# A change to a kernel

A Trainium2 kernel in raw Bass. Each change is traced through the code before it is run; then its result is given, and at the end why.

## The inputs

From the reference program:

~~~python
D_MODEL = 1024
BATCH = 1
SEQ = 256
DEPTH = 2
N_META = 16
RWKV_HEAD_DIM = 64
RWKV_WIDTH = D_MODEL // 4
RWKV_HEADS = RWKV_WIDTH // RWKV_HEAD_DIM
DECAY_LORA = 32
AAA_LORA = 32
GATE_LORA = 64
DIFF_QK_DIM = 64
DIFF_V_DIM = 2 * DIFF_QK_DIM
DIFF_WIDTH = D_MODEL // 2
DIFF_HEADS = DIFF_WIDTH // DIFF_V_DIM
CONV_WIDTH = D_MODEL - RWKV_WIDTH - DIFF_WIDTH
CONV_K = 3
ROPE_THETA = 500000.0
ROPE_DIM = DIFF_QK_DIM // 4
Q_BLOCK = 128
D_FF = 2816
N_EXPERTS = 8
TOP_K = 2
MOE_BLOCK = 256
N_DENSE = (DEPTH + 1) // 2
N_MOE = DEPTH // 2
NORM_EPS = 1e-6
RWKV_GN_EPS = 64e-5
SUBLN_EPS = 1e-5
NEG_INF = -1e30
RWKV_COLS = 3 * RWKV_WIDTH + DECAY_LORA + AAA_LORA + GATE_LORA
DIFF_COLS = 2 * DIFF_HEADS * 2 * DIFF_QK_DIM + DIFF_HEADS * DIFF_V_DIM
CONV_COLS = 3 * CONV_WIDTH
IN_COLS = RWKV_COLS + DIFF_COLS + CONV_COLS
kernel_name = "hymba_rwkv7_diffattn_shortconv_moe"
~~~

The reference program's inputs, by name, type and shape:

~~~text
x: float32 [1, 256, 1024]
meta_tokens: float32 [16, 1024]
mix_norm_g: float32 [2, 1024]
w_in: float32 [2, 1024, 3200]
tm_mu: float32 [2, 896]
tm_w0: float32 [2, 256]
tm_w_decay_up: float32 [2, 32, 256]
tm_a0: float32 [2, 256]
tm_w_a_up: float32 [2, 32, 256]
tm_w_g_up: float32 [2, 64, 256]
tm_k_k: float32 [2, 256]
tm_k_a: float32 [2, 256]
tm_r_k: float32 [2, 4, 64]
tm_gn_g: float32 [2, 256]
tm_gn_b: float32 [2, 256]
da_q_norm_g: float32 [2, 64]
da_k_norm_g: float32 [2, 64]
da_lambda_q1: float32 [2, 64]
da_lambda_k1: float32 [2, 64]
da_lambda_q2: float32 [2, 64]
da_lambda_k2: float32 [2, 64]
da_subln_g: float32 [2, 128]
sc_conv_w: float32 [2, 3, 256]
w_out: float32 [2, 1024, 1024]
ffn_norm_g: float32 [2, 1024]
ffn_w_gate: float32 [1, 1024, 2816]
ffn_w_up: float32 [1, 1024, 2816]
ffn_w_down: float32 [1, 2816, 1024]
router_w: float32 [1, 1024, 8]
moe_w_gate: float32 [1, 8, 1024, 2816]
moe_w_up: float32 [1, 8, 1024, 2816]
moe_w_down: float32 [1, 8, 2816, 1024]
~~~

## The kernel

This version passes the check below. Parts that the changes do not touch are left out, as marked.

~~~python
import math
from collections import namedtuple
from contextlib import ExitStack
import numpy as np
import concourse.bass as bass
from concourse import mybir
F32 = mybir.dt.float32
F32R = mybir.dt.float32r
I32 = mybir.dt.int32
U32 = mybir.dt.uint32
ALU = mybir.AluOpType
ACT = mybir.ActivationFunctionType
AXX = mybir.AxisListType.X
P = 128
D = 1024
DC = D // P
SEQ = 256
# ... lines 18 to 22 left out
DEPTH = 2
# ... lines 24 to 28 left out
NE = 8
TOPK = 2
IN_COLS = 3200
NCH = IN_COLS // P
RWKV_CH, Q_CH, K_CH, V_CH, BG_CH, CG_CH, U_CH = 0, 7, 11, 15, 19, 21, 23
LAM_INIT = [0.8 - 0.6 * math.exp(-0.3 * i) for i in range(DEPTH)]
NORM_EPS, GN_EPS, SUB_EPS = 1e-6, 64e-5, 1e-5
CH = 32
NCHUNK = -(-T // CH)
E_HALF = math.exp(-0.5)
CAP = 96
MAXO = (SEQ * TOPK) // CAP
NIT = NE + MAXO + 1
# ... lines 42 to 47 stand in the diff
PIECE = 2 * P
ROWS = 48
(MIXG, FFNG, MU, W0, A0, KK, KA, RK, GNG, GNB, QG, KG, SUBG, CONV, LAMQ, LAMK) = (
    0, 8, 16, 23, 25, 27, 29, 31, 33, 35, 37, 38, 39, 40, 46, 47)
FIRSTS = (MIXG, FFNG, MU, W0, A0, KK, KA, RK, GNG, GNB, QG, KG, SUBG, CONV, LAMQ, LAMK, ROWS)
def column(l, k):
    g = max(i for i, first in enumerate(FIRSTS) if first <= k)
    return DEPTH * FIRSTS[g] + (FIRSTS[g + 1] - FIRSTS[g]) * l + k - FIRSTS[g]
CONSTS = ["ident", "ones", "blk", "rope", "m16t", "m16", "moff", "m32s", "m32i", "causal", "tri"]
WIDE = ["cos", "sin", "reset", "iota"]
def constants():
    r = np.arange(P)
    a, b = r[:, None], r[None, :]
    c = {
        "ident": a == b,
        "ones": np.ones((P, P)),
# ... lines 64 to 80 left out
    cos, sin = np.ones((P, T), np.float32), np.zeros((P, T), np.float32)
# ... lines 82 to 85 left out
    iota = np.broadcast_to(np.arange(CAP * -(-SEQ // CAP)), (P, CAP * -(-SEQ // CAP)))
    parts = [np.asarray(c[n], np.float32) for n in CONSTS] + [cos, sin, reset, iota]
    return np.ascontiguousarray(np.concatenate([np.asarray(x, np.float32) for x in parts], axis=1))
def build(nc, A, out):
    ctx = ExitStack()
    with ctx:
        def sb(name, shape, dt=F32):
            return ctx.enter_context(nc.sbuf_tensor(name, shape, dt))
        def sems(*names):
            return namedtuple("Semaphores", names)(*(ctx.enter_context(nc.semaphore(n)) for n in names))
        ps = ctx.enter_context(nc.psum_tensor("ps", [P, 8, 512], F32))
        hT = sb("hT", [P, DC, T])
        hnT = sb("hnT", [P, DC, T])
        ring_small = sb("ring_small", [P, SMALL_RING, SLOT])
# ... lines 100 to 102 left out
        wide = CAP * -(-SEQ // CAP)
        cst = sb("cst", [P, P * len(CONSTS) + 3 * T + wide])
        C = namedtuple("Tables", CONSTS)(*(cst[:, P * k:P * k + P] for k in range(len(CONSTS))))
        o = P * len(CONSTS)
        cosT, sinT, resetT = (cst[:, o + k * T:o + (k + 1) * T] for k in range(3))
        iotaT = cst[:, o + 3 * T:o + 3 * T + wide]
# ... lines 109 to 112 left out
        router = sb("router", [P, DC, NE])
        ARENA = 33216
        arena_at = nc.sbuf_base
        arena = sb("arena", [P, ARENA])
        used = [0]
        def carve(*shape):
            n = int(np.prod(shape))
            v = arena[:, used[0]:used[0] + n]
            used[0] += n
            assert used[0] <= ARENA, used[0]
            if len(shape) == 1:
                return v
            names = "abcd"[:len(shape)]
            return v.rearrange(f"p ({' '.join(names)}) -> p {' '.join(names)}",
                               **{n: s for n, s in zip(names, shape)})
        def carve_parts(name, *shape):
            o = -(-used[0] // 8) * 8
            used[0] = o
            carve(int(np.prod(shape)))
            return nc.alloc_sbuf_tensor_at(name, [P, *shape], F32R, offset=arena_at + 4 * o)
        projT = carve(NCH, T + 2)
        sqT = carve(DC, T)
        used[0] = o_at = -(-used[0] // 8) * 8
        oT = carve(DC, T)
        hxT = carve(7, T)
        lora = carve(T)
        lora_w = carve(RW)
        eT, cumT, PtT, AtT, KtT, KhT, aT, gT, kkT, bT, BtT, RtT, bonusT, kks = (carve(2, T) for _ in range(14))
        cvT = kks
        tok_at = used[0]
        tokAV = carve(3, 2, 256)
        tokBK = carve(2, 2, 256)
        mark = used[0]
        m16, mt16, moff, m2, mt2, ntm, qm = (carve(4, P) for _ in range(7))
        rbm, rkm = ([carve(4, P), carve(4, P), carve(4, TILES[2][1])] for _ in range(2))
        wT = carve(2, T)
        nv = carve(256)
        zTok = carve(3, 256)
        uTok = carve(3, 256)
        stT = carve(NCHUNK, 2, NR)
        pst = carve(2, NR)
# ... lines 154 to 160 left out
        used[0] = mark
        xTok = carve(3, D)
        used[0] = o_at
        xp_hi = carve_parts("xp_hi", DC, T)
        used[0] = tok_at
        xp_lo = carve_parts("xp_lo", DC, T)
        assert used[0] <= mark
        used[0] = mark
        wp_hi, wp_lo = carve_parts("wp_hi", IN_PARTS, SLOT), carve_parts("wp_lo", IN_PARTS, SLOT)
        used[0] = 0
        big = carve(BIG_RING - SMALL_RING, SLOT)
        w_hi = carve_parts("w_hi", PARTS, SLOT)
        mark = used[0]
        low_at = used[0] = ARENA - PARTS * SLOT
        w_lo = carve_parts("w_lo", PARTS, SLOT)
        used[0] = mark
        xd_hi, xd_lo = carve_parts("xd_hi", DC, T), carve_parts("xd_lo", DC, T)
        hd_hi, hd_lo = carve_parts("hd_hi", FC, T), carve_parts("hd_lo", FC, T)
        sgd = carve(2, 2, T)
        assert used[0] <= low_at
        hmd = sgd
        used[0] = mark
        xm_hi, xm_lo = carve_parts("xm_hi", DC, CAP), carve_parts("xm_lo", DC, CAP)
        hm_hi, hm_lo = carve_parts("hm_hi", FC, CAP), carve_parts("hm_lo", FC, CAP)
        y_hi, y_lo = carve_parts("y_hi", D), carve_parts("y_lo", D)
        ohT = carve_parts("ohT", SEQ)
        sgm = carve(2, PIECE)
        hmTok = carve(2, PIECE)
        hnTok = carve(NT, D)
        oneh = carve(NT, CAP)
        gsel = carve(NT, 1)
        gslot = carve(1)
        lgS, sel, posx, gates, oh1, oh2, top8 = (carve(NT, NE) for _ in range(7))
# ... lines 194 to 199 stand in the diff
        fsum = sb("fsum", [1, 2, NIT])
# ... lines 201 to 207 stand in the diff
        def rows_piece(w, r0):
            return w[r0:r0 + PIECE, :].rearrange("(c p) n -> p c n", p=P)
        def mixer_loads(l):
            for n0 in range(0, IN_COLS, PIECE):
                n = min(PIECE, IN_COLS - n0)
                yield cols_piece(w_in[l], n0, n), DC * n
            for n0 in range(0, D, PIECE):
                yield cols_piece(w_out[l], n0, PIECE), SLOT
        def ffn_loads(g, u, d):
            for s in range(FF // PIECE):
                yield cols_piece(g, s * PIECE, PIECE), SLOT
                yield cols_piece(u, s * PIECE, PIECE), SLOT
            for s in range(FF // PIECE):
# ... lines 221 to 227 stand in the diff
            if k < MIXN:
                s = k % SMALL_RING
            elif k < MIXN + FFNN:
                s = (k - MIXN + MIXN % SMALL_RING) % BIG_RING
            else:
                s = (k - STATIC + SMALL_RING) % SMALL_RING
            slot_of.append(s)
            prior.append(last[s])
# ... lines 236 to 245 stand in the diff
            "x_mm", "h_ready", "sq_ready", "nsum_mm", "root_ready", "kk_max", "rs_ready", "hn_ready",
            "proj_mm", "proj_act", "proj_dve",
            "shift_d", "hx_ready", "lora_act", "lora_sig", "lora_mm", "lora_out",
            "decay_ready", "exp_ready", "kk_sq", "kk_mm", "bonus_pre", "bonus_mm", "til_ready",
            "tok_mm", "tok_ready", "mat_mm", "mat_ev", "lvl_mm", "lvl_act", "lvl_dve", "q1_ready",
            "wt_mm", "wt_act", "nv_ready",
            "u_mm", "u_ready", "st_mm", "st_ready", "y_mm", "y_sb",
            "gn_mm", "gn_cent", "gn_sq", "gn_root", "gn_inv", "oa_ready", "oc_ready",
            "qk_sq", "qk_mm", "qg_ready", "qcos_ready", "rot_mm", "rot_read", "qk_ready",
            "vt_mm", "vt_ready", "lam_prod", "lam_mm", "lam_exp",
            "sc_mm", "mx_ready", "p_ready", "pd_ready", "pt_mm", "pt_ready", "o_mm", "o_sb", "osq_ready",
            "ob_mm", "ob_root", "ob_inv", "ob_ready", "wout_mm",
# ... lines 258 to 261 left out
            "hntok_mm", "hntok_ready", "lg_mm", "gap_ready", "gap_exp", "sel_ready", "pos_mm", "table_ready",
# ... lines 263 to 266 left out
        def freed(k):
            if MIXN <= k < MIXN + FFNN:
                return S.lo_ready, k - MIXN + 1
            l, q = (0, k) if k < MIXN else (1, k - MIXN - FFNN)
            n_in = -(-IN_COLS // PIECE)
            if q < n_in:
                return S.wp_lo_ready, n_in * l + q + 1
            return S.wout_mm, DC * l + 2 * (q - n_in) + 2
        block = ctx.enter_context(nc.Block())
        def vc(l, k, n=1):
            return vcol[:, column(l, k):column(l, k) + n]
        def bc(ap, n):
            return ap.unsqueeze(1).broadcast_to([ap.shape[0], n, ap.shape[1]])
        def tail(ap, n):
            return ap.unsqueeze(len(ap.shape)).broadcast_to(list(ap.shape) + [n])
# ... lines 282 to 311 left out
        def _(sp):
            sp.dma_start(cst[:], A["consts"]).then_inc(S.consts_in, 16)
            sp.dma_start(xTok[0:META, 0, :], A["meta_tokens"]).then_inc(S.x_in, 16)
            sp.dma_start(xTok[META:P, 0, :], A["x"][0, 0:P - META, :]).then_inc(S.x_in, 16)
            sp.dma_start(xTok[:, 1, :], A["x"][0, P - META:2 * P - META, :]).then_inc(S.x_in, 16)
            sp.dma_start(xTok[0:META, 2, :], A["x"][0, 2 * P - META:SEQ, :]).then_inc(S.x_in, 16)
            sp.wait_ge(S.params_act, 16 * len(tall))
            sp.wait_ge(S.params_pool, 16 * len(halves))
            k = 0
            for stage in (mixer_loads(0),
                          ffn_loads(A["ffn_w_gate"][0], A["ffn_w_up"][0], A["ffn_w_down"][0]),
                          mixer_loads(1)):
                for src, width in stage:
                    s = slot_of[k]
                    if prior[k] is not None:
                        sp.wait_ge(*freed(prior[k]))
                    if MIXN <= k < MIXN + FFNN and SMALL_RING <= s:
                        sp.wait_ge(S.h_ready, 2 * DC)
                    dst = slot(s)[:, 0:width].rearrange("p (c n) -> p c n", c=src.shape[1])
                    sp.dma_start(dst, src).then_inc(loaded[s], 16)
                    k += 1
            def item_loads(i, expert, first, end):
                pieces = list(ffn_loads(*(A[n][0, expert] for n in ("moe_w_gate", "moe_w_up", "moe_w_down"))))
                for j in range(first, end):
                    src = pieces[j][0]
# ... lines 337 to 346 stand in the diff
                item_loads(i, i, SMALL_RING, FFNN)
                item_loads(i + 1, i + 1, 0, PARTS)
            sp.wait_ge(S.table_ready, 1)
            n_items = sp.value_load(ntab[0:1, 0:1], min_val=NE, max_val=NE + MAXO)
            with sp.Fori(NE - 1, n_items) as i:
                expert = sp.value_load(tab[0:1, 0, bass.ds(i, 1)], min_val=0, max_val=NE - 1)
                item_loads(i, expert, PARTS, FFNN)
                expert = sp.value_load(tab[0:1, 0, bass.ds(i + 1, 1)], min_val=0, max_val=NE - 1)
                item_loads(i + 1, expert, 0, PARTS)
            for i, (t0, n) in enumerate(OUT_TILES):
                sp.wait_ge(S.out_act, i + 1)
                sp.wait_ge(S.out_dve, i + 1)
                sp.dma_start(out[0, t0 - META:t0 - META + n, :], hnTok[0:n, i, :]).then_inc(S.out_stored, 16)
            sp.wait_ge(S.out_stored, 16 * NT)
        @block.gpsimd
        def _(pool):
            done = [0]
            def step(ins):
                done[0] += 1
                ins.then_inc(S.pool_chain, 1)
                pool.wait_ge(S.pool_chain, done[0])
            def qk_cosine(l, k):
                pool.wait_ge(S.qg_ready, 8 * l + 4 * k + 4)
                pool.tensor_tensor(cur(Q_CH + 4 * k, 4), hnT[:, 4 * k:4 * k + 4, :], bc(cosT, 4),
                                   ALU.mult).then_inc(S.qcos_ready, 1)
            for first, half, src in halves:
                row = DEPTH * first
                pool.dma_start(vrow[row:row + DEPTH, 64 * half:64 * half + 64], src).then_inc(S.params_pool, 16)
            for k, eps in enumerate((NORM_EPS, GN_EPS, SUB_EPS)):
                pool.memset(epsT[:, k:k + 1], eps).then_inc(S.eps_set, 1)
            for l in range(DEPTH):
# ... lines 378 to 388 left out
                for j in range(3):
# ... lines 390 to 394 left out
                    if j:
                        step(pool.tensor_tensor(oT[:, 6:8, :], oT[:, 6:8, :], cvT, ALU.add))
# ... lines 397 to 399 left out
        def _(act):
            for first, src in tall:
                row = DEPTH * first
                act.dma_start(vrow[row:row + src.shape[0], :], src).then_inc(S.params_act, 16)
# ... lines 404 to 415 left out
            def inverse_root(dst, tmp, src, scale, eps, logged, done, k):
                bias = {} if eps is None else {"bias": epsT[:, eps:eps + 1]}
                act.activation(tmp, src, ACT.Ln, scale=scale, **bias).then_inc(logged, 1)
                act.wait_ge(logged, k)
                act.activation(dst, tmp, ACT.Exp, scale=-0.5).then_inc(done, 1)
# ... lines 421 to 426 left out
            def in_high(l, q):
                k, n = (MIXN + FFNN) * l + q, min(PIECE, IN_COLS - PIECE * q)
                act.wait_ge(loaded[slot_of[k]], 16 * load_value[k])
                if q >= IN_PARTS:
                    act.wait_ge(S.proj_mm, NCH * l + 2 * (q - IN_PARTS) + 2)
                act.activation(wp_hi[:, q % IN_PARTS, 0:DC * n], slot(slot_of[k])[:, 0:DC * n],
# ... lines 433 to 438 left out
            def rwkv_lora_out(l):
                act.wait_ge(S.vhalf_ready, DEPTH)
                for k, dst in ((0, eT), (1, aT)):
                    act.wait_ge(S.lora_mm, 3 * l + k + 1)
                    for p in range(2):
                        act.activation(dst[:, p, :], ps[:, 2 + 2 * k + p, 0:T], ACT.Tanh, scale=0.5,
# ... lines 445 to 453 left out
            def rwkv_tok(l):
                k = 0
                for i, (t0, n) in enumerate(TILES):
                    for bank, dst in ((4, tokAV), (5, tokBK))[:2 if i < 2 else 1]:
                        k += 1
                        act.wait_ge(S.tok_mm, 5 * l + k)
                        act.activation(dst[0:n, i], ps[0:n, bank, :].rearrange("p (a b) -> p a b", a=2),
                                       ACT.Copy).then_inc(S.tok_ready, 1)
            def rwkv_levels(l, i):
# ... lines 463 to 465 left out
                def copy(dst, bank, need):
                    act.wait_ge(S.lvl_mm, at + need)
                    act.activation(dst[0:n, :, 0:n], ps[0:n, bank, :].rearrange("p (h t) -> p h t", h=4)[:, :, 0:n],
# ... lines 469 to 554 left out
            def output(l, h):
                act.wait_ge(S.o_mm, 4 * l + h + 1)
                act.activation(oat[:, h, :], ps[:, 3, 0:T], ACT.Copy).then_inc(S.o_sb, 1)
                act.wait_ge(S.o_sb, 4 * l + h + 1)
                act.activation(sqT[:, h, :], oat[:, h, :], ACT.Square).then_inc(S.osq_ready, 1)
            def high(g, slot_no, value, parts):
                act.wait_ge(loaded[slot_no], value)
                if parts is not None:
                    act.wait_ge(S.parts_used, parts)
                act.activation(w_hi[:, g % PARTS, :], slot(slot_no), ACT.Copy).then_inc(S.hi_ready, 1)
            def dense_high(j):
# ... lines 566 to 573 stand in the diff
                if l:
                    act.wait_ge(S.h_ready, DC * (2 * l + 1))
                squares(2 * l)
                in_high(l, 0)
                norm_root(2 * l)
                act.dma_start(lora_w[0:32, :], A["tm_w_decay_up"][l]).then_inc(S.lora_w_in, 16)
                act.dma_start(lora_w[32:64, :], A["tm_w_a_up"][l]).then_inc(S.lora_w_in, 16)
                act.dma_start(lora_w[64:128, :], A["tm_w_g_up"][l]).then_inc(S.lora_w_in, 16)
                for c in range(DC):
                    act.wait_ge(S.hn_ready, 2 * DC * l + c + 1)
                    act.activation(xp_hi[:, c, :], hnT[:, c, :], ACT.Copy).then_inc(S.xp_hi_ready, 1)
# ... lines 585 to 606 left out
                if l == 0:
# ... lines 608 to 614 left out
                    for j in range(FFNN):
                        s = j // 2
                        if j % 2 and s < FC // 2:
# ... lines 618 to 621 left out
                            act.activation(sgd[:, s % 2], ps[:, b:b + 2, 0:T], ACT.Silu).then_inc(S.silu_ready, 1)
                        if j + PARTS < FFNN:
                            dense_high(j + PARTS)
# ... lines 625 to 640 left out
            for j in range(1, PARTS):
                item_high(0, j)
            def gathered_high(i):
                for half in range(2):
                    act.wait_ge(S.gather_mm, 2 * i + (half + 1))
                    act.activation(xm_hi[:, 4 * half:4 * half + 4, :],
                                   ps[:, 4 + half, 0:4 * CAP].rearrange("p (c t) -> p c t", c=4),
                                   ACT.Copy).then_inc(S.xm_hi_ready, 1)
            def slots_turned(i):
                act.wait_ge(S.oht_mm, i + 1)
# ... lines 651 to 659 stand in the diff
                    if j + PARTS < FFNN:
                        item_high(i, j + PARTS)
                    elif j < FFNN - 1:
                        item_high(i + 1, j + PARTS - FFNN)
                    if j % 2 and s < FC // 2:
                        act.wait_ge(S.parts_used, i * FFNN + (FFNN + j + 1))
                        if s >= 2:
                            act.wait_ge(S.mhid_prod, i * (FC // 2) + (s - 1))
                        act.activation(sgm[0:CAP, s % 2, :], ps[0:CAP, s % 2, 0:PIECE],
                                       ACT.Silu).then_inc(S.msilu_ready, 1)
                    if j % 2 and 1 <= s <= FC // 2:
                        act.wait_ge(S.ht_mm, i * (FC // 2) + s)
                        act.activation(hm_hi[:, 2 * s - 2:2 * s, :],
                                       ps[:, 4 + (s - 1) % 2, 0:2 * CAP].rearrange("p (c t) -> p c t", c=2),
                                       ACT.Copy).then_inc(S.hm_hi_ready, 1)
                act.wait_ge(S.parts_used, i * FFNN + 2 * FFNN)
                for z in range(2):
                    act.activation(y_hi[0:CAP, 512 * z:512 * z + 512], ps[0:CAP, 6 + z, :], ACT.Copy,
                                   scale=gslot[0:CAP, :]).then_inc(S.y_hi_ready, 1)
                item_high(i + 1, PARTS - 1)
# ... lines 680 to 686 left out
        def _(dve):
            done = [0]
            def step(ins):
                done[0] += 1
                ins.then_inc(S.dve_chain, 1)
                dve.wait_ge(S.dve_chain, done[0])
# ... lines 693 to 700 left out
            def in_low(l, q):
                k, n = (MIXN + FFNN) * l + q, min(PIECE, IN_COLS - PIECE * q)
                dve.wait_ge(S.wp_hi_ready, (NCH // 2 + 1) * l + q + 1)
                dve.tensor_tensor(wp_lo[:, q % IN_PARTS, 0:DC * n], slot(slot_of[k])[:, 0:DC * n],
                                  wp_hi[:, q % IN_PARTS, 0:DC * n], ALU.subtract).then_inc(S.wp_lo_ready, 1)
            def hx(l, c):
                dve.scalar_tensor_tensor(out=hxT[:, c, :], in0=sqT[:, c, :], scalar=vc(l, MU + c),
                                         in1=cur(c)[:, 0, :], op0=ALU.mult, op1=ALU.add).then_inc(S.hx_ready, 1)
            R, K, V = hxT[:, 0:2, :], hxT[:, 2:4, :], hxT[:, 4:6, :]
            def prep(l, n):
# ... lines 711 to 713 left out
                if n == 7:
# ... lines 715 to 717 left out
                    dve.tensor_scalar(lora[64:128, :], lora[64:128, :], 0.5, 0.5, ALU.mult,
                                      ALU.add).then_inc(S.lora_sig, 1)
# ... lines 720 to 722 left out
                if n == 11:
                    dve.wait_ge(S.lora_out, 5 * l + 4)
                    step(dve.tensor_scalar(eT, eT, 0.5 * E_HALF, 0.5 * E_HALF, ALU.mult, ALU.add))
                    step(dve.tensor_scalar(aT, aT, 0.5, 0.5, ALU.mult, ALU.add))
                    for p in range(2):
                        step(dve.tensor_tensor_scan(cumT[:, p, :], resetT, eT[:, p, :], 0.0, ALU.mult, ALU.add))
# ... lines 729 to 739 left out
                if n == 15:
                    for p in range(2):
                        step(dve.tensor_scalar(bT[:, p, :], aT[:, p, :], -1.0, vc(l, KA + p), ALU.add, ALU.mult))
                    step(dve.scalar_tensor_tensor(out=K, in0=bT, scalar=1.0, in1=K, op0=ALU.add, op1=ALU.mult))
# ... lines 744 to 772 left out
            def masked(dst, bank, mask, n):
                for q in range(2):
                    ins = dve.tensor_tensor(dst[0:n, q::2, 0:n],
                                            ps[0:n, bank + q, 0:256].rearrange("p (a t) -> p a t", a=2)[:, :, 0:n],
                                            bc(mask[0:n, 0:n], 2), ALU.mult)
                ins.then_inc(S.mat_ev, 1)
            def matrices(l, i):
# ... lines 780 to 782 left out
                def half(k):
                    dst, mask = ((ntm, C.m32s), (rbm[i], C.m32i), (rkm[i], C.m32i))[k // 2]
                    dve.wait_ge(S.mat_mm, at + 3 + k)
                    dve.tensor_tensor(dst[0:n, k % 2::2, 0:n],
                                      ps[0:n, 7, 0:256].rearrange("p (a t) -> p a t", a=2)[:, :, 0:n],
                                      bc(mask[0:n, 0:n], 2), ALU.mult).then_inc(S.mat_ev, 1)
                dve.wait_ge(S.mat_mm, at + 1)
                masked(mt16, 4, C.m16t, n)
                dve.wait_ge(S.mat_mm, at + 2)
                masked(m16, 6, C.m16, n)
                masked(moff, 6, C.moff, n)
                yield
                dve.wait_ge(S.mat_ev, (3 + HALVES) * g + 1)
                dve.tensor_tensor(qm[0:n, :, 0:n], mt16[0:n, :, 0:n], bc(C.ident[0:n, 0:n], 4),
                                  ALU.add).then_inc(S.q1_ready, 1)
# ... lines 798 to 800 left out
                def add_to_q(need, have):
# ... lines 802 to 804 left out
                    dve.tensor_tensor(qm[0:n, :, 0:n], quad(6, n), qm[0:n, :, 0:n], ALU.add).then_inc(S.lvl_dve, 1)
# ... lines 806 to 835 left out
            def chain(l):
                dve.wait_ge(S.wt_act, 6 * l + 6)
                for c in range(NCHUNK):
# ... lines 839 to 841 left out
                    else:
                        dve.wait_ge(S.u_mm, 8 * l + c)
                        for q in range(2):
                            u, z = (x[r:r + n, i, :].rearrange("p (a q v) -> p q a v", q=2, v=NR)[:, q]
                                    for x in (uTok, zTok))
                            ins = dve.tensor_tensor(u, ps[r:r + n, 4 + q, 0:128].rearrange("p (a v) -> p a v", a=2), z,
                                                    ALU.add)
# ... lines 849 to 856 left out
                    else:
                        step(dve.tensor_tensor(pst, stT[:, c], tail(PtT[:, :, CH * c + CH - 1], NR), ALU.mult))
                        dve.wait_ge(S.st_mm, 8 * l + c + 1)
                        dve.tensor_tensor(stT[:, c + 1], new, pst, ALU.add).then_inc(S.st_ready, 1)
                    dve.wait_ge(S.st_ready, 8 * l + c + 1)
                    yield
            def group_norm(l):
                dve.wait_ge(S.gn_mm, 2 * l + 1)
                dve.scalar_tensor_tensor(out=eT, in0=ps[:, 4:6, 0:T], scalar=-1.0 / NR, in1=eT, op0=ALU.mult,
                                         op1=ALU.add).then_inc(S.gn_cent, 1)
# ... lines 867 to 870 left out
                for p in range(2):
                    step(dve.tensor_scalar(eT[:, p, :], eT[:, p, :], vc(l, GNG + p), vc(l, GNB + p), ALU.mult, ALU.add))
                step(dve.tensor_tensor(eT, eT, bonusT, ALU.add))
                dve.tensor_tensor(oT[:, 0:2, :], eT, gT, ALU.mult).then_inc(S.oa_ready, 1)
                yield
            def qk_norm_rope(l, k):
# ... lines 877 to 880 left out
                dve.tensor_tensor(y, ps[:, 0:4, 0:T], bc(sinT, 4), ALU.mult).then_inc(S.rot_read, 1)
                dve.wait_ge(S.rot_read, 2 * l + k + 1)
                step(dve.tensor_tensor(x, x, y, ALU.add))
# ... lines 884 to 894 left out
            def softmax(l):
# ... lines 896 to 900 left out
                def maxima(u):
# ... lines 902 to 905 left out
                    step(dve.tensor_reduce(stat[0:n, b, 4:6], ps[0:n, 0:2, 0:m], AXX, ALU.max))
# ... lines 907 to 941 left out
                    if 1 <= u < 13:
                        difference(u - 1)
                    if u == 13:
                        normalised(3)
                    yield
            def low(g, slot_no):
                dve.tensor_tensor(w_lo[:, g % PARTS, :], slot(slot_no), w_hi[:, g % PARTS, :],
                                  ALU.subtract).then_inc(S.lo_ready, 1)
            def dense_low(j):
                dve.wait_ge(S.hi_ready, j + 1)
# ... lines 952 to 958 stand in the diff
            in_low(0, 0)
            dve.wait_ge(S.vcol_mm, 1)
            dve.tensor_copy(vcol[:], ps[:, 2, 0:DEPTH * ROWS]).then_inc(S.vcol_ready, 1)
            dve.wait_ge(S.vcol_ready, 1)
            for l in range(DEPTH):
                dve.tensor_scalar(vhalf[:, l, 0:2], vc(l, W0, 2), 0.5, None, ALU.mult)
                dve.tensor_scalar(vhalf[:, l, 2:4], vc(l, A0, 2), 0.5, None, ALU.mult).then_inc(S.vhalf_ready, 1)
                dve.tensor_scalar(small[:, 8 + l:9 + l], vc(l, SUBG), 1.0 - LAM_INIT[l], None, ALU.mult)
                dve.tensor_tensor(small[:, l:l + 1], vc(l, LAMQ), vc(l, LAMK), ALU.mult).then_inc(S.lam_prod, 1)
            def lambdas():
                dve.wait_ge(S.lam_exp, 2)
                step(dve.tensor_tensor(small[:, 6:8], small[:, 2:4], small[:, 4:6], ALU.subtract))
                for l in range(DEPTH):
                    step(dve.tensor_scalar(small[:, 6 + l:7 + l], small[:, 6 + l:7 + l], LAM_INIT[l], None, ALU.add))
            for l in range(DEPTH):
# ... lines 974 to 990 left out
                for c in range(DC):
                    dve.wait_ge(S.wout_mm, DC * l + c + 1)
                    dve.tensor_tensor(hT[:, c, :], ps[:, c, 0:T], hT[:, c, :], ALU.add).then_inc(S.h_ready, 1)
# ... lines 994 to 996 left out
                if l == 0:
# ... lines 998 to 1003 left out
                    for j in range(FFNN):
# ... lines 1005 to 1010 left out
                        if j + PARTS < FFNN:
                            dense_low(j + PARTS)
                        if j % 2 and s < FC // 2:
                            dve.wait_ge(S.hd_hi_ready, s + 1)
                            dve.tensor_tensor(hd_lo[:, 2 * s:2 * s + 2, :], hmd[:, s % 2], hd_hi[:, 2 * s:2 * s + 2, :],
                                              ALU.subtract).then_inc(S.hd_lo_ready, 1)
                    for c in range(DC):
                        if c < DC - 1:
                            dve.wait_ge(S.down_mm, c + 1)
                        else:
# ... lines 1021 to 1026 stand in the diff
                step(dve.max(top8[:, i, :], lgS[:, i, :]))
                step(dve.max_index(idx8[:, i, :], top8[:, i, :], lgS[:, i, :]))
            dve.tensor_tensor(gw[:, :, 1], top8[:, :, 1], top8[:, :, 0], ALU.subtract).then_inc(S.gap_ready, 1)
            step(dve.tensor_copy(fidx, idx8[:, :, 0:2]))
            for j, oh in ((0, oh1), (1, oh2)):
                step(dve.tensor_tensor(oh, bc(iotaT[:, 0:NE], NT), tail(fidx[:, :, j], NE), ALU.is_equal))
            dve.tensor_tensor(sel, oh1, oh2, ALU.add).then_inc(S.sel_ready, 1)
            dve.wait_ge(S.gap_exp, 1)
            step(dve.tensor_scalar(gw[:, :, 0], gw[:, :, 1], 1.0, None, ALU.add))
            step(dve.reciprocal(gw[:, :, 0], gw[:, :, 0]))
            step(dve.tensor_tensor(gw[:, :, 1], gw[:, :, 1], gw[:, :, 0], ALU.mult))
            for j, oh in ((0, oh1), (1, oh2)):
                step(dve.tensor_tensor(oh, oh, tail(gw[:, :, j], NE), ALU.mult))
            step(dve.tensor_tensor(gates, oh1, oh2, ALU.add))
            dve.wait_ge(S.pos_mm, 1)
            step(dve.tensor_copy(posx, ps[:, 1, 0:NT * NE].rearrange("p (i e) -> p i e", e=NE)))
            step(dve.scalar_tensor_tensor(out=posx, in0=posx, scalar=1.0, in1=sel, op0=ALU.add, op1=ALU.mult))
            step(dve.tensor_scalar(posx, posx, -1.0, None, ALU.add))
            def one_hot(k):
                if k is None:
                    e, first = 0, 0
                else:
                    e = dve.value_load(tab[0:1, 0, bass.ds(k, 1)], min_val=0, max_val=NE - 1)
                    first = dve.value_load(tab[0:1, 1, bass.ds(k, 1)], min_val=0, max_val=wide - CAP)
                for i, (t0, n) in enumerate(OUT_TILES):
                    dve.tensor_scalar(oneh[0:n, i, :], iotaT[0:n, bass.ds(first, CAP)], posx[0:n, i, bass.ds(e, 1)],
                                      None, ALU.is_equal)
                dve.tensor_copy(gsel, gates[:, :, bass.ds(e, 1)]).then_inc(S.oneh_ready, 1)
            def gathered_low(i):
                for half in range(2):
                    dve.wait_ge(S.xm_hi_ready, 2 * i + (half + 1))
                    dve.tensor_tensor(xm_lo[:, 4 * half:4 * half + 4, :],
                                      ps[:, 4 + half, 0:4 * CAP].rearrange("p (c t) -> p c t", c=4),
                                      xm_hi[:, 4 * half:4 * half + 4, :], ALU.subtract).then_inc(S.xm_lo_ready, 1)
            def slot_gates(i):
                dve.wait_ge(S.gslot_mm, i + 1)
                dve.tensor_copy(gslot[0:CAP, :], ps[0:CAP, 7, 0:1]).then_inc(S.gslot_ready, 1)
# ... lines 1064 to 1092 stand in the diff
                    s = j // 2
                    if j + PARTS < FFNN:
                        item_low(i, j + PARTS)
                    elif j + PARTS == FFNN:
                        item_low(i + 1, 0)
                    if j == FC + 2:
                        one_hot(i + 1)
                    if j % 2 and s < FC // 2:
                        dve.wait_ge(S.msilu_ready, i * (FC // 2) + (s + 1))
                        dve.tensor_tensor(hmTok[0:CAP, s % 2, :], ps[0:CAP, 2 + s % 2, 0:PIECE], sgm[0:CAP, s % 2, :],
                                          ALU.mult).then_inc(S.mhid_prod, 1)
                    if j % 2 and 1 <= s <= FC // 2:
                        dve.wait_ge(S.hm_hi_ready, i * (FC // 2) + s)
                        dve.tensor_tensor(hm_lo[:, 2 * s - 2:2 * s, :],
                                          ps[:, 4 + (s - 1) % 2, 0:2 * CAP].rearrange("p (c t) -> p c t", c=2),
                                          hm_hi[:, 2 * s - 2:2 * s, :], ALU.subtract).then_inc(S.hm_lo_ready, 1)
                for z in range(2):
                    dve.wait_ge(S.y_hi_ready, 2 * i + (z + 1))
                    dve.scalar_tensor_tensor(out=y_lo[0:CAP, 512 * z:512 * z + 512], in0=ps[0:CAP, 6 + z, :],
                                             scalar=gslot[0:CAP, :], in1=y_hi[0:CAP, 512 * z:512 * z + 512],
# ... lines 1113 to 1115 left out
                for c in range(DC):
                    dve.wait_ge(S.scat_mm, DC * i + (c + 1))
                    dve.tensor_tensor(hT[:, c, META:T], ps[:, c % 4, 0:SEQ], hT[:, c, META:T],
                                      ALU.add).then_inc(S.h_item, 1)
# ... lines 1120 to 1125 left out
        def _(pe):
# ... lines 1127 to 1132 left out
            def piece_view(k, n):
                return slot(slot_of[k])[:, 0:DC * n].rearrange("p (c n) -> p c n", c=DC)
            def norm_sum(idx):
                for c in range(DC):
                    if c % 4 == 0:
                        pe.wait_ge(S.sq_ready, 2 * idx + c // 4 + 1)
                    ins = mm(ps[:, NORM_BANK[idx], 0:T], C.ones, sqT[:, c, :], start=c == 0, stop=c == DC - 1)
# ... lines 1140 to 1165 left out
            def head_sums(bank, x, signal):
                for p in range(x.shape[1]):
                    ins = mm(ps[:, bank + p, 0:T], C.blk, x[:, p, :], start=True, stop=True)
                ins.then_inc(signal, 1)
            def token_rows(l):
                V = hxT[:, 4:6, :]
                k = 0
                for i, (t0, n) in enumerate(TILES):
                    for bank, (x, y) in ((4, (AtT, V)), (5, (bT, KhT)))[:2 if i < 2 else 1]:
# ... lines 1175 to 1178 left out
                        for j, z in enumerate((x, y)):
                            for p in range(2):
                                ins = pe.transpose(ps[0:n, bank, 256 * j + P * p:256 * j + P * p + P],
                                                   z[:, p, t0:t0 + n], C.ident)
                        ins.then_inc(S.tok_mm, 1)
                        k += 1
            def matrices(l, i):
# ... lines 1186 to 1239 left out
                if i < 2:
                    for h in range(4):
                        ins = pe.transpose(ps[0:n, 4, P * h:P * h + n], qm[0:n, h, 0:n], C.ident[0:n, 0:n])
# ... lines 1243 to 1329 left out
            def attention(l):
                yield
                for i, (t0, n) in enumerate(TILES):
                    for h in range(4):
                        ins = pe.transpose(ps[0:n, i, P * h:P * h + P], cur(V_CH + h)[:, 0, t0:t0 + n], C.ident)
                    ins.then_inc(S.vt_mm, 1)
                yield
                for k in range(2):
# ... lines 1338 to 1346 left out
                    for c in range(4):
                        ins = mm(ps[:, c, 0:T], C.rope, hnT[:, 4 * k + c, :], start=True, stop=True)
# ... lines 1349 to 1351 left out
                def scores(u):
# ... lines 1353 to 1357 left out
                    for c in range(2):
# ... lines 1359 to 1361 left out
                        ins = mm(ps[0:n, c, t0:m], C.ident[0:n, 0:n], C.causal[0:n, 0:n],
                                 start=False, stop=True, skip_group_check=True)
                    ins.then_inc(S.sc_mm, 1)
                def turn(u):
# ... lines 1366 to 1370 left out
                    for k in range(i + 1):
                        k0, kn = TILES[k]
                        ins = pe.transpose(ps[0:kn, 2, P * k:P * k + n], pd[0:n, u % 2, k0:k0 + kn], C.ident[0:n, 0:n])
                    ins.then_inc(S.pt_mm, 1)
                def values(h):
# ... lines 1376 to 1383 left out
                for u in range(14):
                    if u < 12:
                        scores(u)
                    if u >= 4 and u % 3 == 1:
                        values(u // 3 - 1)
# ... lines 1389 to 1391 left out
                    if u >= 4 and u % 3 == 1:
                        h = u // 3 - 1
                        pe.wait_ge(S.osq_ready, 4 * l + h + 1)
                        mm(ps[:, 3, 0:T], C.ones, sqT[:, h, :], start=True, stop=True).then_inc(S.ob_mm, 1)
                    yield
            EARLY = 4
            def w_out_chunk(l, d):
                k = (MIXN + FFNN) * l + -(-IN_COLS // PIECE) + d // 2
                if d % 2 == 0:
                    pe.wait_ge(loaded[slot_of[k]], 16 * load_value[k])
# ... lines 1402 to 1409 left out
            def project_out(l):
                pe.wait_ge(S.oa_ready, l + 1)
                for d in range(DC):
                    if d < EARLY:
                        k = (MIXN + FFNN) * l + -(-IN_COLS // PIECE) + d // 2
# ... lines 1415 to 1419 left out
                    ins.then_inc(S.wout_mm, 1)
            def split_products(out, lhs, rhs, first, last, swap=False):
                pairs = ((0, 0), (0, 1), (1, 0))
                for k, (a, b) in enumerate(pairs):
                    ins = mm(out, lhs[a], rhs[b], start=first and k == 0, stop=last and k == 2)
                return ins
            def weights(j, width):
                return [w[:, j % PARTS, :].rearrange("p (c n) -> p c n", n=width) for w in (w_hi, w_lo)]
            pe.wait_ge(S.consts_in, 16)
            pe.wait_ge(S.x_in, 64)
            for c in range(DC):
                if c >= 2:
                    pe.wait_ge(S.h_ready, c - 1)
                for i, (t0, n) in enumerate(TILES):
                    ins = pe.transpose(ps[:, c % 2, t0:t0 + n], xTok[0:n, i, P * c:P * c + P], C.ident[0:n, 0:n])
# ... lines 1435 to 1439 left out
            pe.transpose(ps[:, 2, 0:nr], vrow[0:nr, :], C.ident[0:nr, 0:nr]).then_inc(S.vcol_mm, 1)
            pe.wait_ge(S.lam_prod, DEPTH)
            mm(ps[:, 3, 0:DEPTH], C.ones[0:64, :], small[0:64, 0:DEPTH], start=True, stop=True).then_inc(S.lam_mm, 1)
            mm(ps[:, 4, 0:DEPTH], C.ones[64:P, :], small[64:P, 0:DEPTH], start=True, stop=True).then_inc(S.lam_mm, 1)
# ... lines 1444 to 1499 left out
            for i, (t0, n) in enumerate(OUT_TILES):
                ins = group(ps[0:n, 0, NE * i:NE * i + NE], ((hnT[:, c, t0:t0 + n], router[:, c, :])
                                                             for c in range(DC)))
            ins.then_inc(S.lg_mm, 1)
            for k in range(2 * NT):
# ... lines 1505 to 1508 left out
                for c in range(4):
                    ins = pe.transpose(ps[0:n, 2 + half, P * c:P * c + P], hnT[:, 4 * half + c, t0:t0 + n], C.ident)
                ins.then_inc(S.hntok_mm, 1)
            pe.wait_ge(S.sel_ready, 1)
            for i, (t0, n) in enumerate(OUT_TILES):
                group(ps[0:n, 1, NE * i:NE * i + NE],
                      [(C.ones[:, 0:n], sel[:, j, :]) for j in range(i)] + [(C.tri[0:n, 0:n], sel[0:n, i, :])])
            group(ps[0:1, 1, NT * NE:(NT + 1) * NE], [(C.ones[0:n, 0:1], sel[0:n, i, :]) for i, (t0, n) in enumerate(OUT_TILES)]
                  ).then_inc(S.pos_mm, 1)
            pe.wait_ge(S.hntok_ready, 2 * NT)
            def gather(i):
                pe.wait_ge(S.oneh_ready, i + 1)
                for c in range(DC):
                    ins = group(ps[:, 4 + c // 4, CAP * (c % 4):CAP * (c % 4) + CAP],
# ... lines 1523 to 1526 left out
            def turn_slots():
                for i, (t0, n) in enumerate(OUT_TILES):
                    ins = pe.transpose(ps[0:CAP, 6, t0 - META:t0 - META + n], oneh[0:n, i, :], C.ident[0:n, 0:n])
                ins.then_inc(S.oht_mm, 1)
                group(ps[0:CAP, 7, 0:1], ((oneh[0:n, i, :], gsel[0:n, i, :]) for i, (t0, n) in enumerate(OUT_TILES))
# ... lines 1532 to 1534 left out
            pe.wait_ge(S.table_ready, 1)
            n_items = pe.value_load(ntab[0:1, 0:1], min_val=NE, max_val=NE + MAXO)
            with pe.Fori(0, n_items) as it:
                pairs = FC // 2
                for j in range(FFNN):
                    pe.wait_ge(S.lo_ready, it * FFNN + (FFNN + j + 1))
                    s, z = j // 2, j % 2
                    if j < 2 * pairs:
# ... lines 1543 to 1547 left out
                        for c in range(DC):
                            if j == 0 and c % 4 == 0:
                                pe.wait_ge(S.xm_lo_ready, 2 * it + (c // 4 + 1))
                            ins = split_products(ps[0:CAP, 2 * z + s % 2, 0:PIECE], [x[:, c, :] for x in (xm_hi, xm_lo)],
                                                 [x[:, c, :] for x in w], c == 0, c == DC - 1)
                    else:
# ... lines 1554 to 1559 left out
                        for f in (2 * q, 2 * q + 1):
                            for y in range(2):
                                ins = split_products(ps[0:CAP, 6 + y, :], [x[:, f, :] for x in (hm_hi, hm_lo)],
# ... lines 1563 to 1565 left out
                    if z == 1 and 1 <= s <= pairs:
# ... lines 1567 to 1569 left out
                        for half in range(2):
                            ins = pe.transpose(ps[:, 4 + (s - 1) % 2, CAP * half:CAP * half + CAP],
                                               hmTok[0:CAP, (s - 1) % 2, P * half:P * half + P], C.ident[0:CAP, 0:CAP])
                        ins.then_inc(S.ht_mm, 1)
                gather(it + 1)
                for c in range(DC):
# ... lines 1576 to 1581 left out
                    for part, y in enumerate((y_hi, y_lo)):
                        ins = mm(ps[:, c % 4, 0:SEQ], y[0:CAP, P * c:P * c + P], ohT[0:CAP, :],
# ... lines 1584 to 1586 left out
            for i, (t0, n) in enumerate(OUT_TILES):
                for half in range(2):
                    for c in range(4):
                        ins = pe.transpose(ps[0:n, 2 * (i % 2) + half, P * c:P * c + P], hT[:, 4 * half + c, t0:t0 + n],
                                           C.ident)
                    ins.then_inc(S.out_mm, 1)
_OUT = (1, SEQ, D)
def kernel(**inputs):
# ... lines 1595 to 1598 left out
    for name, value in list(inputs.items()) + [("consts", constants())]:
        a = np.ascontiguousarray(value)
        arrays[f"in_{name}"] = a
        A[name] = nc.dram_tensor(f"in_{name}", a.shape, mybir.dt.from_np(a.dtype), kind="ExternalInput").ap()
# ... lines 1603 to 1606 left out
~~~

## The check

Each version is built for the chip and then run in the instruction-level simulator with its race detector on. The run must end, and the outputs must be finite and agree with the reference within bounds. A version can fail by a data race, a semaphore race, a deadlock, NaN or inf, wrong values, a read of memory that it has not written, or a refusal by the build. The simulator fills memory that was never written with NaN and refuses most reads of bytes that still belong to an earlier tile.

## Change 1, to the kernel above

~~~diff
--- before.py
+++ after.py
@@ -42,6 +42,7 @@
 NFLAG = NE * (-(-SEQ // CAP) - 1)
 SMALL_RING = 5
 BIG_RING = 6
+ITEM_RING = 9
 PARTS = 3
 IN_PARTS = 2
 SLOT = 2048
@@ -194,6 +195,8 @@
         fidx, gw = carve(NT, 2), carve(NT, 2)
         cnt, flag, incl, ev, ov = (carve(NFLAG) for _ in range(5))
         eqg, pick = carve(MAXO, NFLAG), carve(MAXO, NFLAG)
+        used[0] = -(-used[0] // 8) * 8
+        more = carve(ITEM_RING - BIG_RING, SLOT)
         assert used[0] <= low_at
         tab = sb("tab", [1, 2, NIT], I32)
         ntab = sb("ntab", [1, 1], I32)
@@ -201,7 +204,9 @@
         stat = sb("stat", [P, 2, 6])
         idx8 = sb("idx8", [P, NT, 8], U32)
         def slot(s):
-            return ring_small[:, s, :] if s < SMALL_RING else big[:, s - SMALL_RING, :]
+            if s < SMALL_RING:
+                return ring_small[:, s, :]
+            return big[:, s - SMALL_RING, :] if s < BIG_RING else more[:, s - BIG_RING, :]
         w_in, w_out = A["w_in"], A["w_out"]
         def cols_piece(w, n0, n):
             return w[:, n0:n0 + n].rearrange("(c p) n -> p c n", p=P)
@@ -221,7 +226,7 @@
                 yield rows_piece(d, s * PIECE), SLOT
         MIXN, FFNN = -(-IN_COLS // PIECE) + D // PIECE, 3 * FF // PIECE
         STATIC = 2 * MIXN + FFNN
-        slot_of, prior, filled = [], [], [0] * BIG_RING
+        slot_of, prior, filled = [], [], [0] * ITEM_RING
         last = [None] * BIG_RING
         load_value = []
         for k in range(STATIC):
@@ -236,10 +241,10 @@
             last[s] = k
             filled[s] += 1
             load_value.append(filled[s])
-        item_prior = [max(k for k in range(-FFNN, j) if (k % FFNN) % BIG_RING == j % BIG_RING) for j in range(FFNN)]
-        per_item = [len(range(s, FFNN, BIG_RING)) for s in range(BIG_RING)]
+        item_prior = [max(k for k in range(-FFNN, j) if (k % FFNN) % ITEM_RING == j % ITEM_RING) for j in range(FFNN)]
+        per_item = [len(range(s, FFNN, ITEM_RING)) for s in range(ITEM_RING)]
         assert FFNN % PARTS == 0
-        loaded = [ctx.enter_context(nc.semaphore(f"piece_in_slot{s}")) for s in range(BIG_RING)]
+        loaded = [ctx.enter_context(nc.semaphore(f"piece_in_slot{s}")) for s in range(ITEM_RING)]
         S = sems(
             "consts_in", "params_act", "params_pool", "x_in", "lora_w_in", "out_stored", "router_in",
             "eps_set", "pads_zero", "vcol_mm", "vcol_ready", "vhalf_ready", "dve_chain", "pool_chain",
@@ -337,10 +342,12 @@
                     if j != 2 * FFNN // 3:
                         after = item_prior[j + 1 if j + 1 == 2 * FFNN // 3 else j]
                         sp.wait_ge(S.lo_ready, i * FFNN + (FFNN + after + 1))
-                    dst = slot(j % BIG_RING).rearrange("p (c n) -> p c n", c=src.shape[1])
-                    sp.dma_start(dst, src).then_inc(loaded[j % BIG_RING], 16)
-            sp.wait_ge(S.wout_mm, 2 * DC)
-            item_loads(0, 0, 0, PARTS)
+                    dst = slot(j % ITEM_RING).rearrange("p (c n) -> p c n", c=src.shape[1])
+                    sp.dma_start(dst, src).then_inc(loaded[j % ITEM_RING], 16)
+            for j in range(SMALL_RING):
+                sp.wait_ge(*freed(last[j]))
+                if j < PARTS:
+                    item_loads(0, 0, j, j + 1)
             with sp.Fori(0, NE - 1) as i:
                 item_loads(i, i, PARTS, SMALL_RING)
                 sp.wait_ge(S.h_ready, 4 * DC)
@@ -566,8 +573,8 @@
                 k = MIXN + j
                 high(j, slot_of[k], 16 * load_value[k], j - PARTS + 1 if j >= PARTS else None)
             def item_high(i, j):
-                q = j % BIG_RING
-                high(j, q, i * (16 * per_item[q]) + 16 * (filled[q] + j // BIG_RING + 1),
+                q = j % ITEM_RING
+                high(j, q, i * (16 * per_item[q]) + 16 * (filled[q] + j // ITEM_RING + 1),
                      i * FFNN + (FFNN + j - PARTS + 1))
             for l in range(DEPTH):
                 log_exp_table()
@@ -651,9 +658,9 @@
                 act.activation(ohT[0:CAP, :], ps[0:CAP, 6, 0:SEQ], ACT.Copy).then_inc(S.oht_ready, 1)
             gathered_high(0)
             slots_turned(0)
+            act.preload_act_table(ACT.Silu)
             act.wait_ge(S.table_ready, 1)
             n_items = act.value_load(ntab[0:1, 0:1], min_val=NE, max_val=NE + MAXO)
-            act.preload_act_table(ACT.Silu)
             with act.Fori(0, n_items) as i:
                 for j in range(FFNN):
                     s = j // 2
@@ -952,7 +959,7 @@
                 low(j, slot_of[MIXN + j])
             def item_low(i, j):
                 dve.wait_ge(S.hi_ready, i * FFNN + (FFNN + j + 1))
-                low(j, j % BIG_RING)
+                low(j, j % ITEM_RING)
             for c in range(DC):
                 dve.wait_ge(S.x_mm, c + 1)
                 dve.tensor_copy(hT[:, c, :], ps[:, c % 2, 0:T]).then_inc(S.h_ready, 1)
@@ -1021,6 +1028,11 @@
                             dve.wait_ge(S.parts_used, FFNN)
                         dve.tensor_tensor(hT[:, c, :], ps[:, c, 0:T], hT[:, c, :], ALU.add).then_inc(S.h_ready, 1)
             item_low(0, 0)
+            for r in range(NFLAG // NE):
+                dve.tensor_copy(ev[0:1, NE * r:NE * r + NE], iotaT[0:1, 0:NE])
+                dve.memset(ov[0:1, NE * r:NE * r + NE], float(CAP * (r + 1)))
+            step(dve.memset(fsum[:], 0.0))
+            step(dve.tensor_copy(fsum[0:1, 0, 0:NE], iotaT[0:1, 0:NE]))
             dve.wait_ge(S.lg_mm, 1)
             step(dve.tensor_copy(lgS, ps[:, 0, 0:NT * NE].rearrange("p (i e) -> p i e", e=NE)))
             for i in range(NT):
@@ -1064,29 +1076,23 @@
             assert PARTS == 3
             step(dve.tensor_copy(cnt[0:1, 0:NE], ps[0:1, 1, NT * NE:(NT + 1) * NE]))
             one_hot(None)
+            for r in range(NFLAG // NE):
+                step(dve.tensor_scalar(flag[0:1, NE * r:NE * r + NE], cnt[0:1, 0:NE], float(CAP * (r + 1)), None,
+                                       ALU.is_gt))
+            step(dve.tensor_tensor_scan(incl[0:1, :], C.ones[0:1, 0:NFLAG], flag[0:1, :], 0.0, ALU.mult, ALU.add))
+            step(dve.tensor_scalar(ntab[:], incl[0:1, NFLAG - 1:NFLAG], float(NE), None, ALU.add))
+            step(dve.tensor_tensor(incl[0:1, :], incl[0:1, :], flag[0:1, :], ALU.mult))
+            step(dve.tensor_tensor(eqg[0:1], bc(incl[0:1, :], MAXO), tail(iotaT[0:1, 1:1 + MAXO], NFLAG), ALU.is_equal))
+            for row, values in ((0, ev), (1, ov)):
+                step(dve.tensor_tensor(pick[0:1], eqg[0:1], bc(values[0:1, :], MAXO), ALU.mult))
+                step(dve.tensor_reduce(fsum[0:1, row, NE:NE + MAXO], pick[0:1], AXX, ALU.add))
+            dve.tensor_copy(tab[:], fsum[:]).then_inc(S.table_ready, 1)
             dve.tensor_copy(small[:, 10:11], small[:, 9:10]).then_inc(S.h_item, DC)
             gathered_low(0)
             for j in range(1, PARTS):
                 item_low(0, j)
+            dve.wait_ge(S.table_ready, 1)
             slot_gates(0)
-            for r in range(NFLAG // NE):
-                step(dve.tensor_scalar(flag[0:1, NE * r:NE * r + NE], cnt[0:1, 0:NE], float(CAP * (r + 1)), None,
-                                       ALU.is_gt))
-                step(dve.tensor_copy(ev[0:1, NE * r:NE * r + NE], iotaT[0:1, 0:NE]))
-                step(dve.memset(ov[0:1, NE * r:NE * r + NE], float(CAP * (r + 1))))
-            step(dve.tensor_tensor_scan(incl[0:1, :], C.ones[0:1, 0:NFLAG], flag[0:1, :], 0.0, ALU.mult, ALU.add))
-            step(dve.memset(fsum[:], 0.0))
-            step(dve.tensor_scalar(fsum[0:1, 1, NIT - 1:NIT], incl[0:1, NFLAG - 1:NFLAG], float(NE), None, ALU.add))
-            step(dve.tensor_copy(ntab[:], fsum[0:1, 1, NIT - 1:NIT]))
-            step(dve.memset(fsum[0:1, 1, NIT - 1:NIT], 0.0))
-            step(dve.tensor_tensor(incl[0:1, :], incl[0:1, :], flag[0:1, :], ALU.mult))
-            step(dve.tensor_tensor(eqg[0:1], bc(incl[0:1, :], MAXO), tail(iotaT[0:1, 1:1 + MAXO], NFLAG), ALU.is_equal))
-            step(dve.tensor_copy(fsum[0:1, 0, 0:NE], iotaT[0:1, 0:NE]))
-            for row, values in ((0, ev), (1, ov)):
-                step(dve.tensor_tensor(pick[0:1], eqg[0:1], bc(values[0:1, :], MAXO), ALU.mult))
-                step(dve.tensor_reduce(fsum[0:1, row, NE:NE + MAXO], pick[0:1], AXX, ALU.add))
-            dve.tensor_copy(tab[:], fsum[:]).then_inc(S.table_ready, 1)
-            dve.wait_ge(S.table_ready, 1)
             n_items = dve.value_load(ntab[0:1, 0:1], min_val=NE, max_val=NE + MAXO)
             with dve.Fori(0, n_items) as i:
                 for j in range(FFNN):
~~~

### Trace

1. Hunks in order.
 - Constant `ITEM_RING = 9`.
 - Arena: `more = carve(3, SLOT)` after `pick`, start rounded to 8.
 - `slot(s)`: slots 6..8 map to `more`.
 - `filled` gets 9 entries; `last` stays at 6.
 - `item_prior`, `per_item` and `loaded` use 9, so three more semaphores.
 - SP: item loads use `j % ITEM_RING`. The wait `wout_mm >= 2 * DC` becomes five `freed(last[j])` waits interleaved with item-0 loads 0..2.
 - ACT: `item_high` uses 9. The Silu preload moves ahead of the `table_ready` wait.
 - DVE: `item_low` uses 9. `ev`, `ov` and `fsum` are filled early. The table block moves before `gathered_low(0)`, and `ntab` is written directly from `incl`.

2. Arena space, in 4-byte words. FC = 22, and `OUT_TILES` covers 256 tokens, so NT = 2. `big` is 0..2048, `w_hi` 2048..8192, and `low_at` = 33216 - 6144 = 27072. Running ends are: xm pair 9728, hm pair 13952, y pair 16000, ohT 16256, sgm 16768, hmTok 17280, hnTok 19328, oneh 19520, gsel and gslot 19523, seven 16-word tables 19635, fidx and gw 19643. With NFLAG = 16 and MAXO = 5, five flags end at 19723 and eqg/pick at 19883. Rounded to 19888, plus 6144, gives 26032. The assert against 27072 holds with 1040 words left. `sb("arena")` keeps its size.

3. Ring arithmetic. FFNN = 33, MIXN = 17, STATIC = 67. Pieces 0..32 modulo 9 give `per_item` = 4 for slots 0..5 and 3 for slots 6..8, which is 33 in all. `item_prior[j]` is j-9 from j = 9 on. For j = 0..5 it is -6..-1 (pieces 27..32 of the previous item), and for j = 6..8 it is -9..-7 (pieces 24..26). Each is the last piece in that slot.

4. Load waits. For j = 21 the code uses `item_prior[22]` = 13, and j = 22 skips its wait. `lo_ready` only grows, so the wait for piece 13 covers piece 12 (slot 3, wanted by 21) and piece 13 (slot 4, wanted by 22). For item i+1, j = 0 waits `33(i+1)+28`, meaning piece 27 of item i has its low part. The slots are read by ACT (high) and then DVE (low), and DVE waits `hi_ready` first, so both reads are finished.

5. Load counts seen by ACT. For slot 7, i = 0, j = 7 the wait is 16·(0+0+1) = 16. At j = 25 it is 16·3 = 48. Item 1, j = 7 gives 48 + 16 = 64, the fourth load. For slot 0, j = 27 gives filled+4, and item 1 piece 0 gives 64+16·(filled+1), the fifth load. These match. A later load of a slot follows the `lo_ready` of its earlier piece, which follows ACT's wait on that count, so no two increments of one slot's semaphore are in flight.

6. Can the ring block? DVE makes low 27 in trip j = 24, while ACT wants item i+1 piece 0 at j = 30. Piece 3 of i+1 needs low 30, made at j = 27. Piece 5 needs low 32, made at j = 29. All come before their use, so no cycle arises.

7. The new SP prologue. Mixer-1 pieces are k = 50..66 with slot (k-62) mod 5, so `last[0..4]` = 62..66. q = 12 gives `wp_lo_ready >= 26`. q = 13..16 give `wout_mm >= 10, 12, 14, 16`. Piece 62 is read by `in_high` and `in_low` only, and 26 is the last count of layer 1. Pieces 63 and up are read by PE; `wout_mm` is incremented in d order after both products of a piece. Slots 3 and 4 are loaded in the Fori after all five waits. `item_loads(0,0,j,j+1)` also waits `lo_ready >= 28..30`, met by the dense stage's 33.

8. What else did the old `wout_mm >= 16` wait protect? Item-0 piece 0 may now arrive during attention, and `item_high(0, 0)` writes `w_hi` part 0 at 2048..4096, inside `projT`. Its `parts_used` wait of 31 is met early. Does ACT reach it before the layer-1 mixer has finished? The call is in left-out lines 625 to 640. The dense stage gives a comparison: its first piece k = 17 is in slot 2, prior 12, freed by `wp_lo_ready >= 13`, so its load also arrives before layer 0's output projection while `dense_high` writes the same bytes. There the order has to come from ACT's own position or waits, not from the load. For the item case the deciding line is unseen; nothing printed shows a race.

9. Who used 19888..26032 before slots 6..8 are loaded? Starting from `oT` at 9032, the mixer holds there, among others, later prefactors, `kks`/`cvT`, the token rows, `m16` and `wp_hi`, and the dense stage holds `hd_lo` and `sgd`. The first load into `more` is j = 6 of item 0, after `sp.wait_ge(S.h_ready, 4 * DC)`. The 32nd `h_ready` follows DVE's wait on `wout_mm` 16, and that follows PE's oa, ob and oc inputs. Dense reads ended before layer 1. Item buffers all end at 19883, so nothing after that point shares `more` among the printed names.

10. Early DVE fills. `ev`, `ov` sit at about 19675..19723 and were mixer or dense space; DVE has already waited for layer 1's last `wout_mm`. The two unsignalled kinds of write are followed by `step(dve.memset(fsum[:], 0.0))`; ScalarE/VectorE queues are strict FIFO per the Trainium skill's PSUM page, and the wait on that later instruction closes them before `pick` reads them. The Trainium skill's Vector engine page's DRAIN warning concerns reads with no semaphore or instruction between; many stepped instructions stand between here. `fsum` is a tensor of its own.

11. Moved table block. `cnt` is stepped before `flag`; `flag` before the scan; `incl` before `ntab`, before its product, before `eqg`. `ntab` = incl[15] + 8 is stepped and taken before `incl` is masked. It is an int32 output from fp32 arithmetic, small whole numbers, so exact; VectorE converts integer operands with fp32 compute. `fsum` gets 0..7, then entries 8..12 in both rows; entry 13 stays 0, as the last prefetch needs. Row 1 entries 0..7 are 0. The old temporary at `NIT - 1` is gone and nothing reads it.

12. Waits on the block. `tab` is signalled by `table_ready`. DVE's own wait now stands before `slot_gates(0)`, ahead of its `value_load` of `ntab` and of `one_hot(i + 1)`. PE, ACT and SP wait for it too, and `ntab` is complete by then. The block needs only `pos_mm`, already waited, so delaying `gathered_low(0)` creates no cycle. PE writes banks 0..3 only after `table_ready`, later than the `cnt` read of bank 1.

13. ACT preload. Between the preload and the loop stand only a wait and a value load; `gap_exp` is earlier. Copies in the loop are cheap functions that the Trainium skill's ScalarE page says every set contains.

14. Semaphores. The printed names come to roughly a hundred plus those in eight left-out lines; three more stay under the 256 on the core, of which some are reserved.

15. Weighing. Ring counts, priors, space and table order all close. The riskiest new access is the early item-0 load into slot 0, closed for the slot itself by `sp.wait_ge(*freed(last[j]))` with `wp_lo_ready >= 26`; its knock-on for `w_hi` over `projT` rests on an unseen ACT position, where the dense stage already tolerates early loads. The forecast is that the version passes, with a race at that place as the remaining risk.

Verdict before the run: it passes the check (chance of passing: 86 in 100).

### Result

The version passed the check.

## Why change 1 passed

A near version failed with a data race:

~~~text
RaceCondition: Single-core race (core 0)
WRITE(arena) without proper synchronization with prior op READ(arena) which is DVE instruction #687, but this WRITE is only synchronized with DVE instructions through #686.
Prior Instruction I-3229 : DVE TensorScalarPtr wait:S[dve_chain]>=170 out=[dt.int32@ntab_set:[[1, 1], [1, 1]]] in=[dt.float32@arena_set+19690:[[33216, 1], [1, 1]], 8] op0=AluOpType.add reverse0=False op1=AluOpType.bypass reverse1=False apply_transpose=False is_tensor_scalar_addr=False is_scalar_tensor_tensor=False is_tensor_tensor_scan=False negate_second_output=False 
[cut]
~~~

From that version to this one:

~~~diff
--- before.py
+++ after.py
@@ -1081,5 +1081,5 @@
                                        ALU.is_gt))
             step(dve.tensor_tensor_scan(incl[0:1, :], C.ones[0:1, 0:NFLAG], flag[0:1, :], 0.0, ALU.mult, ALU.add))
-            dve.tensor_scalar(ntab[:], incl[0:1, NFLAG - 1:NFLAG], float(NE), None, ALU.add)
+            step(dve.tensor_scalar(ntab[:], incl[0:1, NFLAG - 1:NFLAG], float(NE), None, ALU.add))
             step(dve.tensor_tensor(incl[0:1, :], incl[0:1, :], flag[0:1, :], ALU.mult))
             step(dve.tensor_tensor(eqg[0:1], bc(incl[0:1, :], MAXO), tail(iotaT[0:1, 1:1 + MAXO], NFLAG), ALU.is_equal))
~~~

The tightest place is the rewritten table block. The old code moved the count through `fsum`, with a `step` on each move. The new code reads `incl[0:1, NFLAG - 1:NFLAG]` straight into `ntab`, and the next instruction overwrites `incl` in place with `incl * flag`. The line that keeps this right is `step(dve.tensor_scalar(ntab[:], ...))`: `step` increments `dve_chain` and waits for that count, so the read has completed before the product is issued.

The near version lacked only that `step`. Its message names the unprotected read: `out=` `ntab_set`, `in=` `arena_set+19690`. Summing the carves puts `incl` at 19675..19691, so 19690 is `incl[15]`. The write is ordered only "through #686" while the read is #687. The printed part does not name the writer; it is likely the following `incl` product, the next write to those bytes.

The deciding rule comes from the message: queue position on the Vector engine does not order a compute instruction's write after an earlier compute instruction's read of the same bytes; a completed semaphore wait does. The Trainium skill's Vector engine page measures same-engine read-after-write without a semaphore as unsafe. It gives no measurement of this write-after-read, so harm on a chip is not shown; not run.

The nine-slot ring also holds: `item_prior`, `per_item`, `filled` and `loaded` all use `ITEM_RING`.

The trace in hindsight. Step 11 decided it: "`ntab` = incl[15] + 8 is stepped and taken before `incl` is masked". Step 15 nevertheless ranked the early slot-0 load as the riskiest, not this pair.

Step 10 is false in "`ev`, `ov` sit at about 19675..19723": 19675..19691 is `incl`; `ev` and `ov` occupy 19691..19723.

Step 12 is false in "PE writes banks 0..3 only after `table_ready`": the logits go to bank 0, the positions and counts to bank 1, and the `hntok` transposes to banks 2 and 3, all issued before PE's `table_ready` wait. The `cnt` read itself waits for `pos_mm`.

Step 8 rested on left-out lines for `w_hi` over `projT`. The pass settles that doubt for the simulator only.

To carry over. When a rewrite drops a staging copy and reads a buffer that the next instruction on the same Vector queue overwrites in place, check that the read's own completion is waited for before that write.
